# A change to a kernel

A Trainium2 kernel in raw Bass. Each change is traced through the code before it is run; then its result is given, and at the end why.

## The inputs

From the reference program:

~~~python
D_MODEL = 1024
BATCH = 1
SEQ = 1024
DEPTH = 1
DEC_BATCH = 1
DEC_SEQ = 64
PAST_LEN = 512
CHUNK = 64
D_MIX = D_MODEL
D_CONV = D_MIX // 4
D_ATT = D_MIX // 2
D_SC = D_MIX - D_CONV - D_ATT
N_HEADS_B = 8
HEAD_DIM_B = D_ATT // N_HEADS_B
CONV_A_WIDTH = 31
CONV_C_WIDTH = 3
BAND_CHUNKS = 8
BAND_PAST = BAND_CHUNKS * CHUNK
REL_CLIP = 128
N_REL = 2 * REL_CLIP + 1
N_MEM = 256
N_HEADS_X = 4
HEAD_DIM_X = D_MODEL // N_HEADS_X
D_FF = 4 * D_MODEL
EPS = 1e-6
NEG = -1e30
IN_COLS = 2 * D_CONV + 3 * D_ATT + 3 * D_SC
SPLITS = (D_CONV, 2 * D_CONV, 2 * D_CONV + D_ATT, 2 * D_CONV + 2 * D_ATT, 2 * D_CONV + 3 * D_ATT,
          2 * D_CONV + 3 * D_ATT + D_SC, 2 * D_CONV + 3 * D_ATT + 2 * D_SC)
kernel_name = 'hybrid_streaming_encoder_step'
~~~

## The kernel

This version passes the check below. Parts that the changes do not touch are left out, as marked.

~~~python
from contextlib import ExitStack
import numpy as np
import concourse.bass as bass
from concourse import mybir
F32 = mybir.dt.float32
F32R = mybir.dt.float32r
ACT = mybir.ActivationFunctionType
ALU = mybir.AluOpType
AX = mybir.AxisListType
P = 128
D = 1024
KT = D // P
SEQ, DEC = 1024, 64
NCH = 3
CH = 364
T = NCH * CH
TOK = SEQ + DEC
# ... lines 18 to 22 left out
BLK = [128 * b for b in range(8)] + [T - 128]
BC = [(0, 384, (0, 1, 2)), (384, 768, (3, 4, 5)), (768, T, (6, 7, 8))]
# ... lines 25 to 32 left out
S_MEM, S_IN, S_OUT, S_XQ, S_XO, S_UP = 0, 16, 38, 46, 54, 62
# ... lines 34 to 54 left out
        self.w_lo = sem("w_lo")
        self.zero_ready = sem("zero_ready")
        self.const_ready = sem("const_ready")
        self.pad_ready = sem("pad_ready")
        self.tile_done = sem("tile_done")
        self.tile_read = sem("tile_read")
        self.stat_done = sem("stat_done")
        self.stat_read = sem("stat_read")
        self.rc_done = sem("rc_done")
        self.bc_done = sem("bc_done")
# ... lines 65 to 84 left out
        self.state_out = sem("state_out")
        self.conv_step = sem("conv_step")
        self.uc_done = sem("uc_done")
        self.c3_done = sem("c3_done")
        self.yc_done = sem("yc_done")
        self.g_sq = sem("g_sq")
        self.g_sum = sem("g_sum")
        self.xa_sub = sem("xa_sub")
        self.xa_nrm = sem("xa_nrm")
        self.ya_sig = sem("ya_sig")
        self.ya_done = sem("ya_done")
# ... lines 96 to 100 left out
        self.rep_out = sem("rep_out")
        self.bias_in = sem("bias_in")
        self.bias_ready = sem("bias_ready")
        self.cache_in = sem("cache_in")
# ... lines 105 to 110 left out
        self.k_nrm = sem("k_nrm")
        self.v_copy = sem("v_copy")
# ... lines 113 to 189 left out
def build(nc, xT, memT, slabs, wdn, params, rbrev, ctxa, ctxc, kcT, vc, mkcT, mvc,
          o_y, o_ca, o_cc, o_k, o_v, o_kc, o_vc, o_mk, o_mv):
    ctx = ExitStack()
    with ctx:
        base = (nc.sbuf_base + 31) // 32 * 32
        TB = 4 * T
        A0, B0, Y0, W0 = base, base + 16 * TB, base + 32 * TB, base + 40 * TB
        R0 = W0 + 3 * 8192
        def at(name, shape, dt, off):
            return nc.alloc_sbuf_tensor_at(name, shape, dt, offset=off, align_bytes=16)
        def sem(name):
            return ctx.enter_context(nc.semaphore(name))
        A = [at("A_hi", [P, KT * T], F32R, A0), at("A_lo", [P, KT * T], F32R, A0 + 8 * TB)]
# ... lines 203 to 207 left out
        TT = at("square", [P, T], F32, R0)
# ... lines 209 to 211 left out
        ID = at("ident", [P, P], F32, c0)
        ONE = at("ones", [P, 2], F32, c0 + 512)
# ... lines 214 to 222 left out
        EPSC = at("eps", [P, 1], F32, c1 + 192 + 1152)
        GQ = at("gq_scaled", [P, 3], F32, c1 + 192 + 1184)
        MIN = at("neg_max", [P, 4], F32, c1 + 192 + 1216)
# ... lines 226 to 231 left out
        KV = at("mem_kv", [P, 16, NMEM], F32, B0 + 32768)
        VMN = at("mem_v", [P, 2, D], F32, B0 + 49152)
        MSUM = at("mem_sum", [P, NMEM], F32, B0 + 57344)
        RM = at("mem_rstd", [P, NMEM], F32, B0 + 60416)
        RAWM = at("w_raw_mem", [P, 2, D], F32, B0 + 61440)
        def slot(name, i, dt=F32):
            return at(name, [P, T], dt, B0 + i * TB)
        UEW = CA + SEQ + CA + DEC
        UE = at("ua_ext", [P, 2, UEW], F32, B0)
        CAW = UEW - CA
        CAV = at("conv_acc", [P, 2, CAW], F32, B0 + 9216)
        QKV = [slot(f"q_raw{j}", (14, 8, 10, 12)[j]) for j in range(4)] \
# ... lines 244 to 250 stand in the diff
            AT.append(BandOperands(
# ... lines 252 to 263 stand in the diff
        ext_d = nc.dram_tensor("bias_ext_d", [8, 768], F32, kind="Internal").ap()
        rep_d = nc.dram_tensor("bias_rep_d", [P, 8 * 768], F32, kind="Internal").ap()
        y1_d = nc.dram_tensor("y1_d", [KT, P, T], F32, kind="Internal").ap()
        OS = [at(f"o_sq{i}", [P, T], F32, A0 + i * TB) for i in range(2)]
        RAW2 = at("w_raw_b", [P, 2, D], F32, A0 + 2 * TB)
        W2 = [at("w_hi_b", [P, 2, D], F32R, A0 + 2 * TB + 8192), at("w_lo_b", [P, 2, D], F32R, A0 + 2 * TB + 16384)]
        XSQ = [at(f"xq_sq{i}", [P, T], F32, B0 + (6 + i) * TB) for i in range(2)]
        XKV = [at(f"xkv{h}", [P, 4, 512], F32, o) for h, o in
               enumerate((B0 + 10 * TB, B0 + 12 * TB, B0 + 14 * TB, A0 + 8 * TB))]
        XPT = [at(f"xpt{r}", [P, 2, 512], F32, W0 + 8192 + 4096 * r) for r in range(2)]
        XS = at("x_scores", [P, 2, 2, NMEM], F32, W0 + 16384)
# ... lines 275 to 296 left out
        def y(i):
            return Y[:, i * T:(i + 1) * T]
        Y4, Y5 = y(4), y(5)
        PS = ctx.enter_context(nc.psum_tensor("ps", [P, 8, 512], F32))
# ... lines 301 to 317 left out
        def dve_split(e, sl, par):
            e.wait_ge(s.w_hi, sl + 1)
            e.tensor_tensor(WL[:, par], RAW[:, par], WH[:, par].bitcast(F32), ALU.subtract).then_inc(s.w_lo, 1)
# ... lines 321 to 324 left out
        def dve_split_mem(e, i, q):
            e.wait_ge(s.w_hi, i * 4 + (q + 1))
            e.tensor_tensor(WL[:, q % 2], (RAW if q < 2 else RAWM)[:, q % 2], WH[:, q % 2].bitcast(F32), ALU.subtract)\
                .then_inc(s.w_lo, 1)
# ... lines 329 to 334 left out
        def pe_part(e, par, wpar, X, ks, W=None, k0=0, woff=0, first=True, last=True, kwait=None):
            wh, wl = W or (WH, WL)
            for n, k in enumerate(ks):
                if kwait is not None:
                    kwait(k)
                w = slice(woff + k * P, woff + (k + 1) * P)
                for m, (wt, xt) in enumerate(((wh, X[0]), (wh, X[1]), (wl, X[0]))):
                    for c in range(NCH):
                        col = (k0 + k) * T + c * CH
                        ins = e.matmul(PS[:, 3 * par + c, 0:CH], wt[:, wpar, w], xt[:, col:col + CH],
                                       start=(first and n == 0 and m == 0), stop=(last and n == len(ks) - 1 and m == 2))
            if last:
                ins.then_inc(s.tile_done, 1)
# ... lines 348 to 357 left out
        def pe_stat(e, cnt, pairs, rhs, bc_seen):
            if cnt.stat:
                e.wait_ge(s.stat_read, cnt.stat)
            if bc_seen:
                e.wait_ge(s.bc_used, bc_seen)
            for b, t0 in enumerate(BLK):
                for n, src in enumerate(pairs):
                    ins = e.matmul(PS[:, 6, 2 * b:2 * b + 2], src[:, t0:t0 + P], rhs[:, :],
                                   start=(n == 0), stop=(n == len(pairs) - 1))
            ins.then_inc(s.stat_done, 1)
            cnt.stat += 1
        def pe_bcast(e, cnt, src, first_wait=None, chunks=(0, 1, 2)):
# ... lines 370 to 373 left out
            for c in chunks:
# ... lines 375 to 378 left out
                if c == 1:
                    e.wait_ge(s.stat_read, cnt.stat)
# ... lines 381 to 385 left out
                ins.then_inc(s.bc_done, 1)
                cnt.bc += 1
        def act_bcast(e, cnt, dst):
            for c, (lo, hi, blocks) in enumerate(BC):
                bank = 6 if c == 1 else 7
                e.wait_ge(s.bc_done, cnt.bc + 1)
                e.activation(dst[:, lo:hi], PS[:, bank, 0:hi - lo], ACT.Copy).then_inc(s.bc_used, 1)
                cnt.bc += 1
        def act_root(e, cnt, dim):
            e.wait_ge(s.stat_done, cnt.stat + 1)
            if cnt.rc:
                e.wait_ge(s.rc_done, cnt.rc)
            e.activation(CRT[:, :], PS[:, 6, 0:18:2], ACT.Sqrt, bias=EPSC[:, :], scale=1.0 / dim)\
                .then_inc(s.stat_read, 1)
            cnt.stat += 1
            cnt.rc += 1
        def dve_recip(e, cnt):
            e.wait_ge(s.stat_read, cnt.stat + 1)
            if cnt.bc:
                e.wait_ge(s.bc_done, cnt.bc)
            e.reciprocal(CRC[:, :], CRT[:, :]).then_inc(s.rc_done, 1)
            cnt.stat += 1
            cnt.rc += 1
        N_U = 36
        def keys(n):
            b = n % 9
            tiles = min(b + 1, 5)
            cols = 576 if b == 8 else 128 * tiles
# ... lines 414 to 420 left out
        def piece(n, p):
            tiles = keys(n)[0]
            w = 256 * min(2, tiles - 2 * p)
# ... lines 424 to 430 left out
        ITEM_B = {1: 6, 2: 1, 3: 7, 4: 4, 5: 8}
        YA_UNIT = (29, 30, 31)
# ... lines 433 to 438 stand in the diff
                return [(j - 1, 11)] if j else []
            if x is None or (x < 9 and j == 3):
                return []
# ... lines 442 to 451 stand in the diff
            ITEM[0, x] = len(ITEM) + 1
        for n in range(N_U):
            for it in items_a(n) + items_b(n):
                ITEM[it] = len(ITEM) + 1
        ITEM[3, 11] = len(ITEM) + 1
        assert len(ITEM) == N_ITEM + 3
        def score_cols(n, h):
            cols = keys(n)[1]
            c0 = 0 if h == 0 else 1024 - max(0, cols - 512)
            return PS[:, 0:3].rearrange("p a b -> p (a b)")[:, c0:c0 + cols], c0
# ... lines 462 to 634 left out
        def _(g):
            for k in range(KT):
# ... lines 637 to 642 left out
                if k == 0:
                    g.memset(ID[:, :], 0.0).then_inc(s.zero_ready, 1)
# ... lines 645 to 658 left out
            g.wait_ge(s.stat_done, 3)
# ... lines 660 to 668 left out
            g.tensor_scalar(BX[:, :], BX[:, :], -1.0, 0.0, ALU.mult, ALU.add).then_inc(s.bx_done, 1)
# ... lines 670 to 672 left out
            g.dma_start(rep_d, bass.AP(ext_d.tensor, 0, [[0, P], [1, 8 * 768]])).then_inc(s.rep_out, 16)
# ... lines 674 to 677 left out
            g.dma_start(o_ca[0].rearrange("i p n -> p i n"), UE[:, :, SEQ:SEQ + CA]).then_inc(s.state_out, 16)
            g.dma_start(o_ca[1].rearrange("i p n -> p i n"), UE[:, :, UEW - CA:UEW]).then_inc(s.state_out, 16)
            for i in range(2):
                g.wait_ge(s.uc_done, 2 * i + 2)
                g.dma_start(o_cc[0, i], y(i)[:, SEQ:SEQ + CC]).then_inc(s.state_out, 16)
                g.dma_start(o_cc[1, i], y(i)[:, T - CC:T]).then_inc(s.state_out, 16)
# ... lines 684 to 691 stand in the diff
                    g.wait_ge(s.bias_in, 16 * j)
                g.dma_start(BIAS[j % 2][:, :, :], bass.AP(rep_d.tensor, 2 * j * 768 + 127,
                                                          [[8 * 768 - 1, P], [768, 2], [1, 640]])).then_inc(s.bias_in, 16)
                g.wait_ge(s.bias_in, 16 * (j + 1))
                g.memset(BIAS[j % 2][0:64, :, 576:640], BIG).then_inc(s.bias_ready, 1)
                g.wait_ge(s.bias_ready, 2 * j + 1)
                g.memset(BIAS[j % 2][64:128, :, 0:64], BIG).then_inc(s.bias_ready, 1)
            def load_cache(j):
                if j == 0:
                    g.wait_ge(s.stat_done, 14)
                if j >= 2:
# ... lines 703 to 715 stand in the diff
            for k in range(KT):
                if k:
                    g.wait_ge(s.x2_in, 16 * k)
                g.dma_start(y(k), xT[k]).then_inc(s.x2_in, 16)
            for k in range(KT):
                g.wait_ge(s.tile_read, S_OUT + k + 1)
# ... lines 722 to 730 left out
            for m in range(KT):
                g.wait_ge(s.tile_read, S_XO + m + 1)
# ... lines 733 to 804 left out
        def _(e):
# ... lines 806 to 821 left out
            e.activation(MSQ[:, :, :], MR[:, :, :], ACT.Square).then_inc(s.mem_sq, 1)
# ... lines 823 to 828 left out
            e.wait_ge(s.stat_done, 1)
            e.wait_ge(s.const_ready, 6)
            e.activation(CKR[:, 0:2], PS[:, 6, 0:4:2], ACT.Sqrt, bias=EPSC[:, :], scale=1.0 / D)\
                .then_inc(s.stat_read, 1)
            cnt.stat += 1
            e.wait_ge(s.bc_done, 1)
# ... lines 835 to 838 left out
            e.activation(TT[:, :], y(0), ACT.Square).then_inc(s.sq_done, 1)
            def mem_pair(i, ii, q):
# ... lines 841 to 844 left out
                e.activation(TT[:, :], Y[:, bass.ds(i * T, T)], ACT.Square).then_inc(s.sq_done, 1)
# ... lines 846 to 849 left out
            e.wait_ge(s.tile_read, 8)
            e.activation(MSQ[:, :, :], KV[:, 0:8], ACT.Square).then_inc(s.kq_sq, 1)
# ... lines 852 to 857 left out
            e.wait_ge(s.stat_done, cnt.stat + 1)
            e.activation(CKR[:, :], PS[:, 6, 0:16:2], ACT.Sqrt, bias=EPSC[:, :], scale=1.0 / 256)\
                .then_inc(s.stat_read, 1)
            cnt.stat += 1
            win_split(1)
            def sigmoid(i):
                e.wait_ge(s.tile_read, S_IN + 2 + 2 * i)
# ... lines 865 to 868 left out
                e.activation(VMN[:, n // 2, (n % 2) * 512:(n % 2) * 512 + 512], PS[:, 6 + n % 2, :], ACT.Copy)\
                    .then_inc(s.mv_cp, 1)
# ... lines 871 to 893 stand in the diff
                b0, b1 = (0, 6) if part == 0 else (6, 9)
                e.wait_ge(s.bc_done, N_ACT_BC + (ITEM[j + 1, 5] if j < 3 else ITEM[2, 11]))
                e.wait_ge(s.rec_done, 2 * j + part + 1)
                e.activation(RX[:, b0:b1], EREC[:, 9 * j + b0:9 * j + b1].unsqueeze(3).to_broadcast([P, b1 - b0, 2, 64]),
                             ACT.Copy).then_inc(s.rx_ready, 1)
# ... lines 899 to 905 stand in the diff
                    act_bcast(e, cnt, BCC)
                if 11 <= i <= 18:
                    j = i - 11
                    e.wait_ge(s.tile_read, S_IN + 10 + j + 1)
                    e.wait_ge(s.stat_done, cnt.stat)
                    e.activation(TT[:, :], QKV[j][:, :], ACT.Square).then_inc(s.qk_sq, 1)
                    e.wait_ge(s.stat_done, cnt.stat + 1)
                    e.activation(CQR[:, j].rearrange("p b e -> p (b e)"), PS[:, 6, 0:18], ACT.Sqrt,
                                 bias=EPSC[:, :], scale=1.0 / 64).then_inc(s.stat_read, 1)
                    cnt.stat += 1
                if i == 19:
                    e.wait_ge(s.stat_done, cnt.stat + 1)
# ... lines 918 to 933 stand in the diff
                if i == 6:
                    rec_heads(j - 1, 0)
# ... lines 936 to 939 left out
                if i == 1:
                    rstd_heads(j, 0)
                if i == 3:
                    rstd_heads(j, 1)
            def exps(n):
                _, cols, _ = keys(n)
# ... lines 946 to 952 stand in the diff
                e.wait_ge(s.pv_done, 2 * n + 2)
                q0, c0_, w = (P * b, 0, P) if b < 8 else (SEQ, 64, 64)
# ... lines 955 to 961 left out
            def o_square(i):
                e.wait_ge(s.pad_ready, 9)
# ... lines 964 to 966 left out
                e.activation(OS[min(i, 1)][:, :], y(2 + i), ACT.Square).then_inc(s.o_sq, 1)
            def b_hi(k):
                e.wait_ge(s.kv_out, 128)
                e.wait_ge(s.v_copy, 16)
                if k >= 6:
                    e.wait_ge(s.gn_done, 2)
                elif k < 2:
                    e.wait_ge(s.bc_used, N_ACT_BC + 3)
# ... lines 975 to 981 stand in the diff
                if n + 1 < N_U:
                    exps(n + 1)
# ... lines 984 to 1011 left out
            def residual(t0, i, par, norm, acc0):
                m = i * 2 + par
                e.wait_ge(s.tile_read, m + (t0 + 1))
# ... lines 1015 to 1019 left out
                e.activation(TT[:, :], Y[:, bass.ds(m * T, T)], ACT.Square).then_inc(s.sq_done, 1)
# ... lines 1021 to 1036 left out
            for i in range(8):
# ... lines 1038 to 1043 left out
                if i % 2:
                    for k in range(2):
                        e.wait_ge(s.tile_read, S_XQ + 2 * h + k + 1)
                        if h:
                            e.wait_ge(s.stat_done, cnt.stat)
                        e.activation(XSQ[k][:, :], y(2 * h + k), ACT.Square).then_inc(s.xs_sq, 1)
# ... lines 1050 to 1066 left out
            for u in range(N_XU):
                q, last = xgroup(u)
# ... lines 1069 to 1174 left out
        def _(e):
# ... lines 1176 to 1234 left out
            def evac(i, dst):
                e.wait_ge(s.tile_done, S_IN + i + 1)
                e.wait_ge(s.bc_used, 4)
                e.tensor_tensor(chunks(dst), ps_tile(i % 2), chunks(RSTD[:, :]), ALU.mult).then_inc(s.tile_read, 1)
# ... lines 1239 to 1248 left out
            e.wait_ge(s.stat_read, cnt.stat + 1)
            e.reciprocal(CKC[:, :], CKR[:, :]).then_inc(s.ck_rc, 1)
            cnt.stat += 1
            e.memset(UE[:, :, 0:CA], 0.0).then_inc(s.pad_ready, 1)
            win_split(1)
            evac(1, y(3))
            e.wait_ge(s.tile_read, S_MEM + 8)
# ... lines 1256 to 1261 left out
            def glu(i):
                e.wait_ge(s.sig_done, i + 1)
                e.wait_ge(s.tile_read, S_IN + 1 + 2 * i)
                if i == 0:
                    e.wait_ge(s.stat_done, 3)
# ... lines 1267 to 1277 left out
            def conv_taps(n):
                for _ in range(n):
                    j, h = divmod(tap[0], 2)
                    w = par_col("conv_a_w", 2 * j + h)
                    if tap[0] == 0:
                        e.wait_ge(s.ue_done, 4)
                        e.wait_ge(s.ctx_in, 48)
                        e.wait_ge(s.pad_ready, 5)
                    if j == 0:
                        e.tensor_scalar(CAV[:, h], UE[:, h, j:j + CAW], w, par_col("conv_a_b", h), ALU.mult, ALU.add)\
                            .then_inc(s.conv_step, 1)
                    elif j < CA:
                        e.wait_ge(s.conv_step, tap[0] - 1)
                        e.scalar_tensor_tensor(CAV[:, h], UE[:, h, j:j + CAW], w, CAV[:, h], ALU.mult, ALU.add)\
                            .then_inc(s.conv_step, 1)
                    else:
                        e.wait_ge(s.conv_step, tap[0] - 1 if h == 0 else tap[0])
                        if h == 0:
                            e.wait_ge(s.state_out, 16 * 6)
                            e.wait_ge(s.c3_done, 6)
                        for lo, n_, src in ((0, SEQ, 0), (SEQ, DEC, SEQ + CA)):
                            e.scalar_tensor_tensor(y(h)[:, lo:lo + n_], UE[:, h, j + src:j + src + n_], w,
                                                   CAV[:, h, src:src + n_], ALU.mult, ALU.add)\
                                .then_inc(s.conv_step, 1)
                    tap[0] += 1
            def conv_c(i, out):
                for j in range(3):
                    w = par_col("conv_c_w", 2 * j + i)
                    src = y(i)[:, j:j + T - CC]
                    if j == 0:
                        e.wait_ge(s.uc_done, 2 * i + 2)
                        e.wait_ge(s.ctx_in, 48)
                        e.wait_ge(s.pad_ready, 5)
                        e.tensor_scalar(out[:, 0:T - CC], src, w, None, ALU.mult).then_inc(s.c3_done, 1)
                    else:
                        e.wait_ge(s.c3_done, 3 * i + j)
                        e.scalar_tensor_tensor(out[:, 0:T - CC], src, w, out[:, 0:T - CC], ALU.mult, ALU.add)\
# ... lines 1315 to 1325 stand in the diff
                    e.tensor_scalar(GQ[:, 1:3], PAR[:, _cols["xq_norm"]:_cols["xq_norm"] + 2], -0.0625, None, ALU.mult)\
                        .then_inc(s.gq_ready, 1)
                if i in (4, 7):
                    c = (i - 4) // 3
                    e.wait_ge(s.ue_done, 4)
                    evac(i, y(4) if c == 0 else y(2))
                elif i in (5, 8):
                    c = (i - 5) // 3
                    a, b = (y(4), y(5)) if c == 0 else (y(2), y(3))
                    evac(i, b)
                    e.wait_ge(s.tile_read, S_IN + i + 1)
# ... lines 1337 to 1340 left out
                elif i in (6, 9):
# ... lines 1342 to 1345 left out
                    e.wait_ge(s.tile_read, S_IN + i + 1)
                    e.wait_ge(s.c3_done, 3 * c + 3)
                    e.tensor_tensor(y(6 + c)[:, 0:SEQ], b[:, 0:SEQ], a[:, 0:SEQ], ALU.mult).then_inc(s.yc_done, 1)
                    e.tensor_tensor(y(6 + c)[:, SEQ:TOK], b[:, SEQ:TOK], a[:, SEQ + CC:T - CC], ALU.mult)\
                        .then_inc(s.yc_done, 1)
# ... lines 1351 to 1354 left out
                if i == 10:
                    e.wait_ge(s.yc_done, 4)
# ... lines 1357 to 1368 left out
                if i == 19:
                    cnt.stat += 1
                    cnt.bc += 3
                    for h in range(2):
                        e.wait_ge(s.bc_used, cnt.bc)
                        e.tensor_tensor(y(h), y(h), BCM[:, :], ALU.subtract).then_inc(s.xa_sub, 1)
                    group_sum(1)
                if i == 20:
                    dve_recip(e, cnt)
                    cnt.bc += 3
                    for h in range(2):
                        e.wait_ge(s.bc_used, cnt.bc)
                        e.wait_ge(s.xa_sub, 2)
                        e.scalar_tensor_tensor(y(h), y(h), par_col("ln_a_g", h), BCV[:, :], ALU.mult, ALU.mult)\
                            .then_inc(s.xa_nrm, 1)
                    for h in range(2):
# ... lines 1385 to 1393 stand in the diff
                e.scalar_tensor_tensor(dst[:, lo:hi], dst[:, lo:hi], gain, PS[:, bank, 0:hi - lo],
                                       ALU.mult, ALU.mult).then_inc(done, 1)
            def v_copy(j, c):
# ... lines 1397 to 1399 left out
                e.wait_ge(s.bc_done, cnt.bc + 1)
                if j >= 2:
                    e.wait_ge(s.pv_done, 18 * (j - 1))
                e.tensor_copy(r.V[:, 3 * c:3 * c + nb], PS[:, bank, 0:nb * P].rearrange("p (b n) -> p b n", n=P))\
                    .then_inc(s.v_copy, 1)
                if c == 2:
                    e.tensor_copy(r.V[0:64, 8], PS[0:64, bank, 256:384]).then_inc(s.v_copy, 1)
            def item(j, x):
                assert cnt.bc - N_DVE_BC + 1 == ITEM[j, x]
                if j == 4:
                    ya_norm(x)
                elif x < 3:
                    heads_nrm(QKV[j], GQ[:, 0:1], s.q_nrm, x, item_bank(j, x))
                elif x < 6:
                    heads_nrm(QKV[4 + j], par_col("k_norm"), s.k_nrm, x - 3, item_bank(j, x))
                elif x < 9:
                    v_copy(j, x - 6)
                else:
                    o_divide(j, x - 9)
                cnt.bc += 1
            N_DVE_BC = cnt.bc
            def biased(n):
                _, cols, off = keys(n)
                j = n // 9
                e.wait_ge(s.bias_ready, 2 * j + 2)
                e.wait_ge(s.s_done, S_CUM[n + 1])
                if n >= 2:
                    e.wait_ge(s.t_done, CUM[n - 1])
# ... lines 1428 to 1434 stand in the diff
                e.wait_ge(s.exp_done, 2 * (9 * j + b1))
                e.reciprocal(EREC[:, 9 * j + b0:9 * j + b1].rearrange("p b h -> p (b h)"),
                             ESUM[:, 9 * j + b0:9 * j + b1].rearrange("p b h -> p (b h)")).then_inc(s.rec_done, 1)
            def o_divide(j, c):
                lo, hi, blocks = BC[c]
                hi = min(hi, TOK)
                e.wait_ge(s.o_used, 9 * j + blocks[-1] + 1)
                e.wait_ge(s.bc_done, cnt.bc + 1)
                e.tensor_tensor(y(2 + j)[:, lo:hi], y(2 + j)[:, lo:hi], PS[:, 3, 0:hi - lo], ALU.mult).then_inc(s.o_div, 1)
            def pt_copy(n):
                for p in range(1, pieces(n)):
                    rows, w = piece(n, p)
                    e.wait_ge(s.t_done, CUM[n] + p + 1)
# ... lines 1448 to 1457 stand in the diff
                e.wait_ge(s.o_sum, i - 1)
                e.tensor_tensor(OS[0][:, :], OS[0][:, :], OS[1][:, :], ALU.add).then_inc(s.o_sum, 1)
            def b_lo(n, k):
# ... lines 1461 to 1466 left out
            def ya_norm(c):
                lo, hi, _ = BC[c]
                e.wait_ge(s.bc_done, cnt.bc + 1)
                for h in range(2):
                    ins = e.scalar_tensor_tensor(y(h)[:, lo:hi], y(h)[:, lo:hi], par_col("out_norm", h),
# ... lines 1472 to 1481 stand in the diff
                if n % 9 == 8:
                    exp_recip(n // 9, 6, 9)
                pt_copy(n)
                for j, x in items_a(n):
                    item(j, x)
                if n + 2 < N_U:
# ... lines 1488 to 1493 stand in the diff
                    b_lo(0, 6)
                if n == 31:
# ... lines 1496 to 1498 left out
                if n in (33, 34):
                    dve_split2(e, S_OUT + n - 33, n - 33)
            b_lo(2, 0)
            item(3, 11)
# ... lines 1503 to 1518 left out
            def residual(t0, i, par, norm, src_in, acc0):
                m = i * 2 + par
                e.wait_ge(s.tile_done, m + (t0 + 1))
                e.wait_ge(src_in, m * 16 + 16)
                ym = Y[:, bass.ds(m * T, T)]
                e.tensor_tensor(chunks(ym), ps_tile(par), chunks(ym), ALU.add).then_inc(s.tile_read, 1)
                e.wait_ge(s.a_hi, m + (acc0 + 1))
                e.wait_ge(s.tile_read, m + (t0 + 1))
# ... lines 1527 to 1531 left out
                e.tensor_tensor(ACC[:, :], ACC[:, :], TT[:, :], ALU.add).then_inc(s.acc_done, 1)
# ... lines 1533 to 1539 left out
            def xevac(i):
# ... lines 1541 to 1544 left out
                e.tensor_tensor(chunks(y(i)), ps_tile(i % 2), chunks(RSTD[:, :]), ALU.mult).then_inc(s.tile_read, 1)
            def xq_nrm(h, chunks):
                e.wait_ge(s.xs_sq, 2 * h + 2)
                for c in chunks:
                    lo, hi, _ = BC[c]
                    e.wait_ge(s.bc_done, cnt.bc + 1)
                    if c == 0:
                        e.wait_ge(s.tile_read, S_XQ + 2 * h + 2)
# ... lines 1553 to 1615 left out
            for u in range(N_XU):
# ... lines 1617 to 1620 left out
                q, last = xgroup(u)
# ... lines 1622 to 1802 left out
        def _(e):
# ... lines 1804 to 1821 left out
            ins.then_inc(s.stat_done, 1)
# ... lines 1823 to 1826 left out
            ins.then_inc(s.bc_done, 1)
            cnt.bc += 1
            e.wait_ge(s.w_lo, 2)
            mem_tile(1)
            with e.Fori(1, 8) as i:
                for par in range(2):
                    e.wait_ge(s.w_lo, i * 2 + par + 1)
                    e.wait_ge(s.tile_read, i * 2 + par - 1)
                    mem_tile(par)
            def win_tile(i):
                e.wait_ge(s.w_lo, S_IN + i + 1)
                e.wait_ge(s.tile_read, S_IN + i - 1)
                pe_tile(e, i % 2, i % 2, A, kwait=(lambda k: e.wait_ge(s.a_lo, k + 1)) if i == 0 else None)
# ... lines 1840 to 1848 left out
            e.wait_ge(s.w_lo, S_IN + 2)
            e.wait_ge(s.tile_read, S_IN)
# ... lines 1851 to 1861 left out
            ins.then_inc(s.stat_done, 1)
            cnt.stat += 1
            e.wait_ge(s.w_lo, S_IN + 3)
            e.wait_ge(s.tile_read, S_IN + 1)
            half_tile(0, 2, A)
            e.wait_ge(s.ck_rc, 2)
            e.wait_ge(s.stat_read, cnt.stat)
            for h in range(4):
                for b in range(2):
                    c = 2 * h + b
                    ins = e.transpose(PS[:, 6 + h // 2, (c % 4) * P:(c % 4 + 1) * P],
                                      CKC[:, c:c + 1].to_broadcast([P, P]), ID[:, :])
                if h % 2:
                    ins.then_inc(s.mk_bc, 1)
            half_tile(1, 2, A)
            for n in range(4):
# ... lines 1878 to 1881 left out
                for f in range(4):
                    ins = e.transpose(PS[:, 6 + n % 2, f * P:(f + 1) * P],
# ... lines 1884 to 1890 stand in the diff
                if i == 11:
                    e.wait_ge(s.g_sum, 1)
                    pe_stat(e, cnt, (TT[:, :],), ONE, cnt.bc)
                if 12 <= i <= 19:
                    j = i - 12
                    e.wait_ge(s.qk_sq, j + 1)
                    pe_stat(e, cnt, (TT[:, :],), SEL, cnt.bc)
                if i == 12:
                    n_rc += 1
                    pe_bcast(e, cnt, crc, rc_wait(n_rc))
                if i == 19:
                    e.wait_ge(s.conv_step, 64)
                    pe_stat(e, cnt, (y(0), y(1)), ONE, cnt.bc)
                    st = cnt.stat
                    pe_bcast(e, cnt, lambda b: CRT[:, b:b + 1].to_broadcast([P, P]), lambda: e.wait_ge(s.stat_read, st))
                if i == 20:
                    e.wait_ge(s.g_sum, 2)
# ... lines 1908 to 1917 stand in the diff
                    e.wait_ge(s.bc_used, N_PE_BC + x + 1)
                elif which < 2:
                    e.wait_ge((s.q_nrm, s.k_nrm)[which], 3 * j + c + 1)
                elif which == 2:
                    e.wait_ge(s.v_copy, 4 * j + c + (2 if c == 2 else 1))
                else:
                    e.wait_ge(s.o_div, 3 * j + c + 1)
            def item(j, x):
                which, c = divmod(x, 3)
                bank = item_bank(j, x)
                if last[bank]:
                    consumed(*last[bank])
                elif bank == 7:
                    e.wait_ge(s.bc_used, cnt.bc)
                elif bank == 6:
                    e.wait_ge(s.bc_used, cnt.bc - 2)
                    e.wait_ge(s.stat_read, cnt.stat)
                if j == 4:
                    e.wait_ge(s.rc_done, n_rc)
                    for b in BC[c][2]:
                        t0 = BLK[b] - BC[c][0]
                        ins = e.transpose(PS[:, bank, t0:t0 + P], crc(b), ID[:, :])
                    ins.then_inc(s.bc_done, 1)
                    cnt.bc += 1
                    last[bank] = (j, x)
                    return
                if which == 2:
                    for b in range(3 * c, 3 * c + 3):
                        w = P if b < 8 else 64
                        ins = e.transpose(PS[0:w, bank, (b % 3) * P:(b % 3 + 1) * P],
# ... lines 1948 to 1954 stand in the diff
                ins.then_inc(s.bc_done, 1)
                cnt.bc += 1
                last[bank] = (j, x)
            last = {3: None, 6: None, 7: None}
            N_PE_BC = cnt.bc
            def scores(n):
                j, b = divmod(n, 9)
                r, Q, K = AT[j % 2], QKV[j], QKV[4 + j]
                tiles, cols, _ = keys(n)
                if b in (0, 3, 6):
                    e.wait_ge(s.q_nrm, 3 * j + b // 3 + 1)
                    e.wait_ge(s.k_nrm, 3 * j + b // 3 + 1)
                if b == 8:
                    e.wait_ge(s.cache_in, 32 * (j + 1))
                if n:
                    e.wait_ge(s.ttr_done, 2 * n)
                q0 = P * b if b < 8 else TOK - P
                if b < 8:
                    k0 = P * max(0, b - 4)
                    tail = cols - 512
                    M = [(K, k0, min(512, cols), 0), (K, k0 + max(0, tail), min(512, cols), max(0, tail))]
                    X = [(K, k0 + 512, tail, 512), (K, k0, tail, 0)]
                else:
                    tail = 64
                    M = [(r.KC, 0, 512, 0), (r.KC, 64, 448, 64)]
                    X = [(K, SEQ, 64, 512), (r.KC, 0, 64, 0)]
                def part(h, op):
                    keys_, k, w, c = op
                    rows = slice(64 * h, 64 * h + 64)
                    return e.matmul(score_cols(n, h)[0][:, c:c + w], Q[rows, q0:q0 + P], keys_[rows, k:k + w],
                                    start=True, stop=True)
                if tail <= 0:
                    for h in range(2):
                        part(h, M[h]).then_inc(s.s_done, 1)
                    return
                part(1, M[1])
                if b == 8:
                    part(1, (K, SEQ, 64, 512))
                part(0, X[0]).then_inc(s.s_done, 1)
                part(0, M[0]).then_inc(s.s_done, 1)
                e.wait_ge(s.s_done, S_CUM[n] + 1)
                part(1, X[1]).then_inc(s.s_done, 1)
            def transposes(n):
                tiles, cols, _ = keys(n)
                for p in range(pieces(n)):
                    if n and p == 0:
                        e.wait_ge(s.pt_act, n)
                    elif n and CUM_D[n]:
                        e.wait_ge(s.pt_dve, CUM_D[n - 1] + min(p, pieces(n - 1) - 1))
                    if p == 2 and last[6]:
                        consumed(*last[6])
                        last[6] = None
                    for h in range(2):
                        e.wait_ge(s.exp_done, 2 * n + h + 1)
# ... lines 2009 to 2015 stand in the diff
                r = AT[j % 2]
                tiles, cols, _ = keys(n)
                if b == 0:
                    e.wait_ge(s.v_copy, 4 * j + 4)
                if n:
                    e.wait_ge(s.o_used, n)
                for kt in range(tiles):
                    if kt == 0:
                        e.wait_ge(s.pt_act, n + 1)
                    elif kt % 2 == 0:
                        e.wait_ge(s.pt_dve, CUM_D[n] + kt // 2)
                    w = min(P, cols - kt * P)
                    if b < 8:
                        lhs = r.V[:, max(0, b - 4) + kt]
                    else:
                        lhs = r.VC[:, kt] if kt < 4 else r.V[0:w, 8]
                    rhs = PT[n % 2][0:w, kt] if kt < 4 else PT5[n % 2][0:w, :]
                    for h in range(2):
                        rows = slice(64 * h, 64 * h + 64)
                        ins = e.matmul(PS[rows, 7, 0:P], lhs[:, rows], rhs[:, h * P:(h + 1) * P],
# ... lines 2036 to 2046 stand in the diff
                    values(n - 1)
                for j, x in items_a(n):
                    item(j, x)
                if n + 2 < N_U:
                    scores(n + 2)
                for j, x in items_b(n):
                    item(j, x)
            values(N_U - 1)
            item(3, 11)
            cnt.other = N_ITEM
            order = K_AC + K_O
            def out_part(i, ks):
                e.wait_ge(s.w_lo, S_OUT + i + 1)
                pe_part(e, i, i, B, ks, W=W2, first=ks[0] == order[0], last=ks[-1] == order[-1],
                        kwait=lambda k: e.wait_ge(s.b_lo, order.index(k) + 1))
# ... lines 2062 to 2067 left out
            pe_bcast(e, cnt, crc, rc_wait(n_rc))
# ... lines 2069 to 2072 left out
            with e.Fori(1, 4) as i:
                for par in range(2):
                    e.wait_ge(s.w_lo, i * 2 + (S_OUT + par + 1))
                    e.wait_ge(s.tile_read, i * 2 + (S_OUT + par - 1))
                    pe_tile(e, par, par, B)
            def xq_tile(i):
                e.wait_ge(s.w_lo, S_XQ + i + 1)
                e.wait_ge(s.tile_read, S_XQ + i - 1)
                pe_tile(e, i % 2, i % 2, A, kwait=(lambda k: e.wait_ge(s.a_lo, 9 + k)) if i == 0 else None)
# ... lines 2082 to 2089 left out
            e.wait_ge(s.w_lo, S_XQ + 2)
            e.wait_ge(s.tile_read, S_XQ)
            half_tile(0, 1, A)
            pe_bcast(e, cnt, crc, rc_wait(n_rc))
            half_tile(1, 1, A)
            N_BC_X = cnt.bc
            for h in range(3):
# ... lines 2097 to 2102 left out
                pe_bcast(e, cnt, crc, rc_wait(n_rc), chunks=(0, 1))
# ... lines 2104 to 2152 left out
            for u in range(N_XU):
# ... lines 2154 to 2164 left out
                q, last = xgroup(u)
# ... lines 2166 to 2267 left out
def layout(inp):
# ... lines 2269 to 2278 left out
    def cols(v):
        return v.reshape(-1, P).T
    par = np.concatenate([
        cols(f("norm_mix")[0]), cols(f("norm_x")[0]), cols(f("norm_ff")[0]), cols(f("norm_mem")[0]),
        cols(f("out_norm")[0]), cols(f("ln_a_g")[0]), cols(f("ln_a_b")[0]), cols(f("conv_a_b")[0]),
        cols(f("conv_a_w")[0]), cols(f("conv_c_w")[0]), cols(np.tile(f("q_norm")[0], 2)),
        cols(np.tile(f("k_norm")[0], 2)), cols(f("xq_norm")[0]), cols(f("xk_norm")[0])], axis=1)
# ... lines 2286 to 2316 left out
~~~

## The check

Each version is built for the chip and then run in the instruction-level simulator with its race detector on. The run must end, and the outputs must be finite and agree with the reference within bounds. A version can fail by a data race, a semaphore race, a deadlock, NaN or inf, wrong values, a read of memory that it has not written, or a refusal by the build. The simulator fills memory that was never written with NaN and refuses most reads of bytes that still belong to an earlier tile.

## Change 1, to the kernel above

~~~diff
--- before.py
+++ after.py
@@ -244,7 +244,7 @@
             + [slot(f"k_raw{j}", (15, 9, 11, 13)[j]) for j in range(4)] \
             + [slot(f"v_raw{j}", 7 - j) for j in range(4)]
         BCC, BCM, BCV = slot("bc_c", 6), slot("bc_mean", 4), slot("bc_var", 0)
-        SGM = [slot("sig0", 2), slot("sig1", 3)]
+        SGM = [at("sig0", [P, T], F32, B0 + 9488), at("sig1", [P, T], F32, B0 + 9488 + TB)]
         AT = []
         for r in range(2):
             o = A0 + 8 * r * TB
@@ -252,12 +252,13 @@
                 V=at(f"v{r}", [P, 9, P], F32, o + 4 * TB),
                 KC=at(f"kc{r}", [P, 512], F32, o + 4 * TB + 9216),
                 VC=at(f"vc{r}", [P, 4, P], F32, o + 4 * TB + 13312)))
-        SS = [at(f"scores{r}", [P, 2, 640], F32, B0 + 5120 * r) for r in range(2)]
-        BIAS = [at("bias0", [P, 2, 640], F32, B0 + 10240), at("bias1", [P, 2, 640], F32, W0 + 18432)]
+        SS = [[at(f"scores{r}{h}", [P, 640], F32, B0 + o) for h, o in enumerate(offs)]
+              for r, offs in enumerate(((9488, 12048), (14608, 0)))]
+        BIAS = [at("bias0", [P, 2, 640], F32, B0 + TB), at("bias1", [P, 2, 640], F32, W0 + 18432)]
         PT = [at(f"pt{r}", [P, 4, 256], F32, W0 + 5120 * r) for r in range(2)]
         PT5 = [at(f"pt5{r}", [P, 256], F32, W0 + 5120 * r + 4096) for r in range(2)]
         RX = at("rstd_heads", [P, 9, 2, 64], F32, R0)
-        RX0 = at("rstd_heads_q0", [P, 9, 2, 64], F32, B0 + 4128)
+        RX0 = [at(f"rstd_heads_{n}0", [P, 9, 2, 64], F32, Y0 + 3 * TB + o) for n, o in (("q", 0), ("k", 4608))]
         ESUM = at("exp_sums", [P, 36, 2], F32, c1 + 192)
         EREC = at("exp_recs", [P, 36, 2], F32, c1 + 192 + 288)
         BX = at("bias_ext", [8, 768], F32, B0 + 5 * TB)
@@ -433,6 +434,8 @@
         def items_a(n):
             j, i = divmod(n, 9)
             x = ITEM_A.get(i)
+            if n in LATE_ITEMS:
+                return [(0, z) for z in LATE_ITEMS[n]]
             if n in YA_UNIT:
                 return [(4, n - YA_UNIT[0])]
             if x == -1:
@@ -442,10 +445,13 @@
             return [(j if x >= 9 else j + 1, x)]
         def items_b(n):
             j, i = divmod(n, 9)
+            if n == 0:
+                return [(0, 5)]
             return [(j + 1, ITEM_B[i])] if i in ITEM_B and j < 3 else []
-        FIRST_ITEMS = (0, 3, 1, 2, 4, 5, 6, 7, 8)
+        FIRST_ITEMS = (0, 3, 1, 4, 6)
+        LATE_ITEMS = {0: (2,), 1: (7,), 6: (8,)}
         def item_bank(j, x):
-            return 3 if j or x >= 9 else 7 - FIRST_ITEMS.index(x) % 2
+            return 7 - FIRST_ITEMS.index(x) % 2 if j == 0 and x in FIRST_ITEMS else 3
         N_ITEM = 48
         ITEM = {}
         for x in FIRST_ITEMS:
@@ -684,8 +690,10 @@
             def load_bias(j):
                 if j >= 2:
                     g.wait_ge(s.ttr_done, 18 * (j - 1))
+                elif j == 0:
+                    g.wait_ge(s.conv_step, 64)
+                    g.wait_ge(s.state_out, 96)
                 else:
-                    g.wait_ge(s.ya_done, 2)
                     g.wait_ge(s.w_lo, S_OUT)
                     g.wait_ge(s.tile_done, S_OUT)
                 if j >= 1:
@@ -703,13 +711,15 @@
                     g.wait_ge(s.pv_done, 18 * (j - 1))
                 g.dma_start(AT[j % 2].KC[:, :], kcT[j]).then_inc(s.cache_in, 16)
                 g.dma_start(AT[j % 2].VC[:, :, :], vc[:, :, j * P:(j + 1) * P].rearrange("a p n -> p a n")).then_inc(s.cache_in, 16)
+            g.wait_ge(s.rep_out, 16)
+            load_bias(0)
             g.wait_ge(s.tile_read, S_IN + 22)
             for j in range(4):
                 g.dma_start(o_v[j], QKV[8 + j][:, 512:TOK]).then_inc(s.kv_out, 16)
-            g.wait_ge(s.rep_out, 16)
             for j in range(4):
                 load_cache(j)
-                load_bias(j)
+                if j:
+                    load_bias(j)
                 g.wait_ge(s.k_nrm, 3 * j + 3)
                 g.dma_start(o_k[j], QKV[4 + j][:, 512:TOK]).then_inc(s.kv_out, 16)
             g.wait_ge(s.b_lo, 8)
@@ -871,23 +881,23 @@
             win_split(2)
             win_split(3)
             sigmoid(1)
-            def group_sq(tiles, ready, cnt_ready):
+            def group_sq(tiles, ready, cnt_ready, other):
                 e.wait_ge(ready, cnt_ready)
                 e.wait_ge(s.stat_done, cnt.stat)
                 e.activation(TT[:, :], tiles[0], ACT.Square).then_inc(s.g_sq, 1)
-                e.activation(Y4, tiles[1], ACT.Square).then_inc(s.g_sq, 1)
+                e.activation(other, tiles[1], ACT.Square).then_inc(s.g_sq, 1)
             def rstd_heads(j, which):
-                if j == 0 and which == 0:
+                if j == 0:
                     e.wait_ge(s.cq_rc, 1)
-                    e.wait_ge(s.xa_nrm, 2)
-                elif j == 0:
+                    e.wait_ge(s.g_sum, 1)
+                elif j == 1 and which == 0:
                     e.wait_ge(s.stat_done, 14)
                     e.wait_ge(s.tile_read, S_OUT)
                 elif which == 0:
-                    e.wait_ge(s.bc_done, N_ACT_BC + (ITEM[j - 2, 11] if j > 1 else ITEM[0, 5]))
+                    e.wait_ge(s.bc_done, N_ACT_BC + ITEM[j - 2, 11])
                 else:
                     e.wait_ge(s.bc_done, N_ACT_BC + ITEM[j, 2])
-                e.activation((RX0 if j == which == 0 else RX)[:, :, :, :],
+                e.activation((RX if j else RX0[which])[:, :, :, :],
                              CQC[:, j + 4 * which].unsqueeze(3).to_broadcast([P, 9, 2, 64]), ACT.Copy)\
                     .then_inc(s.rx_ready, 1)
             def rec_heads(j, part):
@@ -899,7 +909,7 @@
             for i in range(4, 22):
                 win_split(i)
                 if i == 10:
-                    group_sq((y(6), y(7)), s.yc_done, 4)
+                    group_sq((y(6), y(7)), s.yc_done, 4, y(4))
                 if i == 11:
                     act_root(e, cnt, 256)
                 if i == 12:
@@ -918,16 +928,17 @@
                     e.activation(CRT[:, :], PS[:, 6, 0:18:2], ACT.Copy, scale=1.0 / 256).then_inc(s.stat_read, 1)
                     cnt.stat += 1
                     act_bcast(e, cnt, BCM)
-                    group_sq((y(0), y(1)), s.xa_sub, 2)
+                    group_sq((y(0), y(1)), s.xa_sub, 2, y(2))
                 if i == 20:
+                    rstd_heads(0, 0)
+                    rstd_heads(0, 1)
                     act_root(e, cnt, 256)
                     act_bcast(e, cnt, BCV)
                     for h in range(2):
                         e.wait_ge(s.xa_nrm, h + 1)
                         e.activation(SGM[h][:, :], y(h), ACT.Sigmoid, bias=par_col("ln_a_b", h)).then_inc(s.ya_sig, 1)
-                    group_sq((y(0), y(1)), s.ya_done, 2)
+                    group_sq((y(0), y(1)), s.ya_done, 2, y(2))
                 if i == 21:
-                    rstd_heads(0, 0)
                     act_root(e, cnt, 256)
             def prepare(n):
                 j, i = n // 9 + 1, n % 9
@@ -946,7 +957,7 @@
                 for h in range(2):
                     e.wait_ge(s.ttr_done, 2 * n + h + 1)
                     m = 2 * (n % 2) + h
-                    e.activation(SS[n % 2][:, h, 0:cols], SS[n % 2][:, h, 0:cols], ACT.Exp, bias=MIN[:, m:m + 1],
+                    e.activation(SS[n % 2][h][:, 0:cols], SS[n % 2][h][:, 0:cols], ACT.Exp, bias=MIN[:, m:m + 1],
                                  scale=-1.0, accum_out=ESUM[:, n, h:h + 1]).then_inc(s.exp_done, 1)
             def o_out(n):
                 j, b = divmod(n, 9)
@@ -975,7 +986,6 @@
                 e.activation(B[0][:, k * T:(k + 1) * T], y(k), ACT.Copy).then_inc(s.b_hi, 1)
             N_ACT_BC = cnt.bc
             cnt.bc += N_ITEM + 3
-            rstd_heads(0, 1)
             exps(0)
             for n in range(N_U):
                 pt_copy(n)
@@ -1315,11 +1325,11 @@
                             .then_inc(s.c3_done, 1)
             def group_sum(n):
                 e.wait_ge(s.g_sq, 2 * n + 2)
-                e.tensor_tensor(TT[:, :], TT[:, :], Y4, ALU.add).then_inc(s.g_sum, 1)
-            for i in range(4, 22):
+                e.tensor_tensor(TT[:, :], TT[:, :], y(2) if n else y(4), ALU.add).then_inc(s.g_sum, 1)
+            for i in range(4, 21):
                 win_split(i)
-                if i == 21:
-                    e.wait_ge(s.stat_read, 13)
+                if i == 20:
+                    e.wait_ge(s.stat_read, 12)
                     e.reciprocal(CQC[:, :, :, :].rearrange("p j b e -> p (j b e)"),
                                  CQR[:, :, :, :].rearrange("p j b e -> p (j b e)")).then_inc(s.cq_rc, 1)
                     e.tensor_scalar(GQ[:, 0:1], par_col("q_norm"), -0.125, None, ALU.mult).then_inc(s.gq_ready, 1)
@@ -1385,9 +1395,6 @@
                         e.wait_ge(s.ya_sig, h + 1)
                         e.scalar_tensor_tensor(y(h), y(h), par_col("ln_a_b", h), SGM[h][:, :], ALU.add, ALU.mult)\
                             .then_inc(s.ya_done, 1)
-                    group_sum(2)
-                if i == 21:
-                    dve_recip(e, cnt)
             def heads_nrm(dst, gain, done, c, bank):
                 lo, hi, _ = BC[c]
                 e.wait_ge(s.bc_done, cnt.bc + 1)
@@ -1428,7 +1435,7 @@
                 for h in range(2):
                     m = 2 * (n % 2) + h
                     e.tensor_tensor_reduce(
-                        out=SS[n % 2][:, h, 0:cols], in0=score_cols(n, h)[0],
+                        out=SS[n % 2][h][:, 0:cols], in0=score_cols(n, h)[0],
                         in1=BIAS[j % 2][:, h, off:off + cols], scale=1.0, scalar=3e38, op0=ALU.add, op1=ALU.min,
                         accum_out=MIN[:, m:m + 1]).then_inc(s.ttr_done, 1)
             def exp_recip(j, b0, b1):
@@ -1448,10 +1455,6 @@
                     if n >= 2:
                         e.wait_ge(s.pv_done, 2 * (n - 1))
                     e.tensor_copy(pt_piece(n, p), PS[0:rows, 4 + p, 0:w]).then_inc(s.pt_dve, 1)
-            e.wait_ge(s.g_sum, 3)
-            e.wait_ge(s.stat_done, 14)
-            for i in range(2, 6):
-                e.memset(y(i)[:, TOK:T], 0.0).then_inc(s.pad_ready, 1)
             e.wait_ge(s.gq_ready, 2)
             def o_add(i):
                 e.wait_ge(s.o_sq, i + 1)
@@ -1472,10 +1475,15 @@
                                                  PS[:, 3, 0:hi - lo], ALU.mult, ALU.mult)
                 ins.then_inc(s.bc_used, 1)
             e.wait_ge(s.ya_done, 2)
-            for n, x in enumerate(FIRST_ITEMS):
+            item(0, 0)
+            item(0, 3)
+            group_sum(2)
+            biased(0)
+            evac(21, QKV[11][:, :])
+            biased(1)
+            dve_recip(e, cnt)
+            for x in FIRST_ITEMS[2:]:
                 item(0, x)
-                if n in (1, 3):
-                    biased(n // 2)
             for n in range(N_U):
                 if n % 9 == 6:
                     exp_recip(n // 9, 0, 6)
@@ -1488,6 +1496,10 @@
                     biased(n + 2)
                 for j, x in items_b(n):
                     item(j, x)
+                if n == 4:
+                    e.wait_ge(s.bc_done, N_DVE_BC + ITEM[0, 5])
+                    for i in range(2, 6):
+                        e.memset(y(i)[:, TOK:T], 0.0).then_inc(s.pad_ready, 1)
                 if n == 29:
                     o_add(1)
                 if n == 30:
@@ -1884,7 +1896,7 @@
                                       KV[:, 8 + 4 * (n % 2) + f, (n // 2) * P:(n // 2 + 1) * P], ID[:, :])
                 ins.then_inc(s.mv_tr, 1)
             n_rc = 1
-            for i in range(3, 22):
+            for i in range(3, 21):
                 win_tile(i)
                 if i == 4:
                     e.wait_ge(s.mv_cp, 4)
@@ -1908,10 +1920,6 @@
                     pe_stat(e, cnt, (TT[:, :],), ONE, cnt.bc)
                     n_rc += 1
                     pe_bcast(e, cnt, crc, rc_wait(n_rc))
-                if i == 21:
-                    e.wait_ge(s.g_sum, 3)
-                    pe_stat(e, cnt, (TT[:, :],), ONE, cnt.bc)
-                    n_rc += 1
             def consumed(j, x):
                 which, c = divmod(x, 3)
                 if j == 4:
@@ -1948,7 +1956,7 @@
                                           QKV[8 + j][:, b * P:b * P + w], ID[:, :])
                 else:
                     e.wait_ge(s.rx_ready, RXN[j, which if which < 2 else 3 if c == 2 else 2])
-                    rx = RX0 if j == which == 0 else RX
+                    rx = RX0[which] if j == 0 and which < 2 else RX
                     for b in (BC[c][2] if c < 2 or which < 3 else (8, 6, 7)):
                         t0 = (BLK[b] if which < 3 else P * b if b < 8 else TOK - P) - BC[c][0]
                         ins = e.transpose(PS[:, bank, t0:t0 + P], rx[:, b].rearrange("p e d -> p (e d)"), ID[:, :])
@@ -2009,7 +2017,7 @@
                         for kt in range(2 * p, min(2 * p + 2, tiles)):
                             w = min(P, cols - kt * P)
                             t0 = (kt % 2) * 256 + h * P
-                            ins = e.transpose(PS[0:w, 4 + p, t0:t0 + P], SS[n % 2][:, h, kt * P:kt * P + w], ID[:, :])
+                            ins = e.transpose(PS[0:w, 4 + p, t0:t0 + P], SS[n % 2][h][:, kt * P:kt * P + w], ID[:, :])
                     ins.then_inc(s.t_done, 1)
             def values(n):
                 j, b = divmod(n, 9)
@@ -2036,11 +2044,25 @@
                                        start=(kt == 0), stop=(kt == tiles - 1))
                         if kt == tiles - 1:
                             ins.then_inc(s.pv_done, 1)
-            for n, x in enumerate(FIRST_ITEMS):
+            e.wait_ge(s.w_lo, S_OUT)
+            e.wait_ge(s.tile_read, S_OUT - 2)
+            pe_part(e, 1, 1, A, range(4), last=False)
+            item(0, 0)
+            item(0, 3)
+            pe_part(e, 1, 1, A, (4, 5), first=False, last=False)
+            e.wait_ge(s.g_sum, 3)
+            e.wait_ge(s.k_nrm, 1)
+            pe_stat(e, cnt, (TT[:, :],), ONE, N_PE_BC)
+            n_rc += 1
+            e.wait_ge(s.tile_read, S_OUT - 1)
+            scores(0)
+            pe_part(e, 1, 1, A, (6, 7), first=False)
+            scores(1)
+            for x in FIRST_ITEMS[2:]:
+                if x == 4:
+                    e.wait_ge(s.stat_read, cnt.stat)
                 item(0, x)
-                if n in (1, 3):
-                    e.wait_ge(s.tile_read, S_OUT)
-                    scores(n // 2)
+            e.wait_ge(s.tile_read, S_OUT)
             for n in range(N_U):
                 transposes(n)
                 if n:
~~~

### Trace

1. Hunks in order.
 - SGM moves from slots 2 and 3 to B0+9488 and B0+9488+TB, with TB = 4·1092 = 4368.
 - SS becomes four 2560-byte tiles at 9488, 12048, 14608 and 0. BIAS[0] moves to B0+4368 (to 9488). RX0 becomes two 4608-byte tiles at Y0+3TB.
 - `items_a`/`items_b` gain LATE_ITEMS and (0,5) at n=0. FIRST_ITEMS shrinks to (0,3,1,4,6).
 - Pool: `load_bias(0)` runs early, on `conv_step` 64 and `state_out` 96.
 - ACT: `group_sq` gains `other`; `rstd_heads(0,·)` moves to i==20; `rstd_heads(0,1)` leaves the attention prologue.
 - DVE: the loop stops at 20, `cq_rc` now waits for `stat_read` 12, `evac(21)` is explicit, the pad memsets move to n==4.
 - PE: the loop stops at 20, tile 21 is split with `pe_part`, the third group statistic sits inside it.

2. SBUF map in region B0. CAV occupies B0+9216 for 2·CAW·4 bytes. With CA=30, UEW = 30+1024+30+64 = 1148 and CAW = 1118, so CAV ends at 9216+8944 = 18160. UE ends at 9184. SGM covers 9488 to 18224, SS 9488 to 17168 plus 0 to 2560, BIAS[0] 4368 to 9488. QKV slots start at slot 4 (v_raw3 = 7−3 = 4), byte 17472. SGM's 18224 overruns slot 4 by 752 bytes. Slot 4 is also BCM, and later v_raw3, which is QKV[11].

3. Is BCM live when SGM[1] is written? BCM is written at i==19 by `act_bcast(e, cnt, BCM)` and read by DVE's `xa_sub`. SGM[1] is written after `e.wait_ge(s.xa_nrm, h + 1)`, which follows `xa_sub` on DVE. BCM is dead. CAV's last read is conv tap 61, before `xa_sub`. Closed.

4. QKV[11] is written by `evac(21, QKV[11][:, :])` on DVE, after `e.wait_ge(s.ya_done, 2)`. SGM[1]'s last reader is the `ya_done` instruction. The write is ordered after it. SS: `biased(0)` writes 9488 to 14608 over SGM after `ya_done` 2; `biased(1)` writes 14608 to 17168 and 0 to 2560. The latter lies in UE and in BCV, slot 0, 0 to 4368. BCV's last reader is `xa_nrm`, earlier on DVE and waited through `ya_sig`. UE's conv reads are done; its `state_out` DMAs (o_ca) read UE. DVE waited `state_out` 96 at the last tap. Closed.

5. BIAS[0] at 4368 to 9488 overlaps UE (to 9184) and CAV's first 272 bytes. Pool waits `conv_step` 64: 62 taps plus two more for the split last taps give 64. `state_out` 96 is six DMAs. BCV ends at 4368, where BIAS[0] starts. SGM starts at 9488, where BIAS[0] ends. BX at B0+5TB = 21840 is untouched.

6. Does early `load_bias(0)` lead to a cycle? It waits on `conv_step` 64, reached by DVE before i==19's PE statistic, and on `rep_out`. For j=0 it no longer waits `ya_done`. Pool's later order only changes by moving this up. `tile_read` S_IN+22 follows from `evac(21)`, which follows `biased(0)`, which needs `bias_ready` 2. Pool issues that before its S_IN+22 wait, so there is no cycle there.

7. RX0 at Y0+3TB takes 9216 bytes: y(3), y(4) and 480 bytes of y(5). Written at i==20 after `cq_rc` 1 and `g_sum` 1. Who else uses y(3..5)? y(4), y(5) hold conv_c data for c=0, y(2), y(3) for c=1; their last reads are `yc_done` 4. `g_sum` 1 comes after `group_sq`, which waited `yc_done` 4, and it also reads y(4). The second and third squares go to y(2), which RX0 avoids. Readers: PE items 0..5 of j=0. The `state_out` DMAs read y(0), y(1). The pads write y(2..5)[TOK:T], and y(3) columns TOK on overlap RX0.

8. DVE at n==4 waits `bc_done` N_DVE_BC+ITEM[0,5]. Are PE's items 2 and 5 done by then? FIRST_ITEMS number 1 to 5; n=0 gives (0,2)=6, then items_b (0,5)=7. After 7, RX0 is dead. The y(2) pad comes after `group_sum(2)` on DVE, which reads y(2). But attention output `o_out(n)` on ACT writes y(2+j) columns q0.. from n=0: y(2) only up to TOK for j=0, y(3) from n=9. For j=1, ACT writing y(3) at n=9 needs `pv_done`, after PE's items. Could items of j=0 reading RX0 be outrun? PE issues item (0,5) at n=0, before `values(9)`, in program order, with MATMULs completing in order as the Trainium skill's TensorE page states. Closed.

9. `pad_ready` count: consumers wait 5 at conv and 9 in `o_square`. The increments still total 4. `o_square` comes late, near n=29. Closed.

10. ITEM check: items_a(0) returns [(0,2)], n=1 [(0,7)], n=6 [(0,8)]. This override precedes the use of the ITEM_A lookup, so does it drop an ITEM_A entry? The ITEM_A definition is left out, but `assert len(ITEM) == N_ITEM + 3` with N_ITEM=48 tests totals: 51. Only j=0 at n=0,1,6 can be displaced. j=0 items number 9 (5+3+1), as before. ITEM_B at n=0 has no key 0, so nothing is lost there. In `items_a`, `x < 9 and j == 3` means j=0..2 each supply next-pair items; ITEM_B has five of nine (6,1,7,4,8), ITEM_A supplies 0,3,2,5 plus 9,10,11. The printed `-1` case returns `[(j - 1, 11)] if j else []`, so for j=0 it was empty. The i=1 and 6 keys of ITEM_A are not printed; the heads order suggests i=2,4,5,7,8 and others. The unseen dictionary cannot be resolved here.

11. Bank of (0,2): 3, since it is not in FIRST_ITEMS. PS bank 3 at that moment: par 1 of `pe_part` writes banks 3 to 5. `evac(21)` reads bank 3. PE waits `tile_read` S_OUT (=S_IN+22) before the n loop. `transposes` use 4+p, also behind that wait. `scores(0)`/`scores(1)` use banks 0 to 2, and `e.wait_ge(s.tile_read, S_OUT - 1)` covers tile 20 (par 0).

12. Does item (0,0), before `tile_read` S_OUT−1, clash? It uses bank 7, and (0,3) bank 6. `last[7]` is None, so it waits `bc_used` cnt.bc; bank 6 waits `stat_read` cnt.stat. PE's cnt.stat excludes the third group there. ACT: at i==21 `act_root` waits `stat_done` 14, which PE posts after (0,3) is consumed through `k_nrm` 1. `pe_stat` writes bank 6 after `k_nrm` 1: correct. Item x=1 takes bank 7, x=4 bank 6 with `stat_read` waited explicitly, x=6 bank 7.

13. DVE order: items 0 and 3, `group_sum(2)`, `biased(0)`, `evac(21)`, `biased(1)`, `dve_recip`. PE order: half tile, item 0, item 3, more tile, statistic, `scores(0)`, rest of tile, `scores(1)`. `biased(0)` needs scores(0), whose PE predecessors need `g_sum` 3 and `k_nrm` 1 only. scores(0) also waits `q_nrm` 1, `k_nrm` 1. scores(1) waits `ttr_done` 2, from `biased(0)`. `dve_recip` waits `stat_read` cnt.stat+1, ACT's act_root at i==21, and `bc_done` cnt.bc, i.e. two items already done. No cycle.

14. `win_split(21)`: ACT still runs i to 21. DVE's loop stops at 20. `win_split(i)` at DVE i probably prepares tile i+1 or i+2: `win_split(1)` precedes `evac(1)` and `win_tile(i)` waits `w_lo` S_IN+i+1. If DVE's `win_split(i)` produced only slab i, slab 21's low half would be missing and PE's `e.wait_ge(s.w_lo, S_OUT)` would hang; its body is left out. Before `evac(1)` only `win_split(1)` is visible, and `win_split(2)`, `win_split(3)` then 4.. on ACT match i to i+1 or more, possibly with a guard at 21. PE needs tile i+1's weights while tile i runs, so a look-ahead body is consistent with i=20 making slab 21.

15. `cq_rc` at DVE i==20 waits `stat_read` 12. Statistics: 1 mem, 2, then 3 before glu; g1 at PE i=11 is the 4th; heads i=12..19 are 5 to 12; mean 13; variance 14... The pass code used 13 at i=21, and third group needs stat_done 14, so the 14th is the variance or the third group. With `load_cache` waiting `stat_done` 14 and the third group last, counts are 2 before g1: g1=3, heads=4..11, mean=12, var=13, third=14. So 12 includes the mean, and heads are covered. DVE waits it at i==20, after `group_sum(1)`; mean's `stat_read` came at i=19. ACT's `rstd_heads(0,·)` at i==20 waits `cq_rc`, posted early in DVE's i==20, before its `dve_recip`. No cycle.

16. RX for j=1: `rstd_heads(1,0)` waits `stat_done` 14 and `tile_read` S_OUT before writing RX at R0, shared with TT. TT's last reader is the third `pe_stat` (14) and no earlier RX use exists, since j=0 uses RX0. `rx_ready` counts stay in ACT order: (0,0),(0,1), then `prepare`. RXN is left out, but the order is unchanged.

17. `group_sq` third call: TT rewritten after `stat_done` cnt.stat, y(2) rewritten after `ya_done` 2, which follows `group_sum(1)` on DVE, and TT's earlier reader is the variance statistic. `load_cache(0)` writes A-region tiles after `stat_done` 14. AT[0] is at A0+…: this is A_hi. The statistic now precedes the last part, `pe_part(e, 1, 1, A, (6, 7), ...)`, so `stat_done` 14 no longer means A is fully read. Pool, however, reaches load_cache after `tile_read` S_IN+22, which is after tile 21. ACT's first `pt_copy` writes W0, behind PE's transposes. Closed. v tiles (A0+4TB) are written by DVE's v_copy (0,6), after `evac(21)`. Closed.

18. Weights: PT at W0 and BIAS[1] at W0+18432 wait on `tile_done` S_OUT or on PE transposes issued after `tile_read` S_OUT. EXP on SS[0] before that touches only B0 and the small `MIN` and `ESUM` tiles, not W0. Its second tile at 12048 to 14608 and SGM are ordered by `ttr_done`.

19. Weighing. The riskiest new access is RX0 over y(3..5), closed by `g_sum` 1 before it and by `bc_done` ITEM[0,5] before the pads; the next is SGM[1] reaching 752 bytes into slot 4, closed by `ya_done` 2 before `evac(21)`. The remaining doubt is the unprinted `win_split` body and ITEM_A keys. The forecast is that the version passes.

Verdict before the run: it passes the check (chance of passing: 71 in 100).

### Result

The version deadlocked.

~~~text
DeadlockException: Deadlock detected!
simulate(): machine quiescent with 7 timeline(s) still parked — deadlock:
  Core 0: PE waits for DVE, DVE waits for PE.
  The program has branches, so an instruction said to be still to come may never run.
  Core 0: PE is stuck at I-8811 (EventSemaphore, just before kernel.py:2043): v_copy (Sem168) is 1 and must be >= 4. DVE I-4199 (TensorCopy, kernel.py:1410) would add 1, but DVE is stuck at it; 14 more instructions would add to it.
  Core 0: DVE is stuck at I-4199 (TensorCopy, kernel.py:1410): bc_done (Sem120) is 20 and must be >= 21. PE I-8817 (Matmult, kernel.py:1955) would add 1, but comes 5 instructions after I-8811, where PE is stuck; 64 more instructions would add to it.
  Core 0: ACT is stuck at I-1669 (Activation, kernel.py:966): pv_done (Sem177) is 0 and must be >= 2. PE I-8812 (Matmult, kernel.py:2043) would add 1, but comes 1 instruction after I-8811, where PE is stuck; 71 more instructions would add to it.
  Core 0: PL is stuck at I-769 (DMACopy, kernel.py:724): k_nrm (Sem167) is 3 and must be >= 6. DVE I-4238 (TensorScalarPtr, kernel.py:1401) would add 1, but comes 29 instructions after I-4199, where DVE is stuck; 8 more instructions would add to it.
  Core 0: SP is stuck at I-264 (EventSemaphore, just before kernel.py:567): pv_done (Sem177) is 0 and must be >= 54. PE I-8812 (Matmult, kernel.py:2043) would add 1, but comes 1 instruction after I-8811, where PE is stuck; 71 more instructions would add to it.
~~~

## Trying a fix

PE is stuck in `values(0)`, at `e.wait_ge(s.v_copy, 4 * j + 4)`, with `v_copy` at 1. DVE waits for `bc_done` 21 in item (0,7), which PE issues after that wait. At n=1 PE runs `values(n - 1)` before `items_a(n)`, so `LATE_ITEMS = {0: (2,), 1: (7,), 6: (8,)}` leaves three of the four counts behind it. Weakening that wait alone would not do: (1,6), (1,7), (1,8) run at n=1, 3, 5, before (0,8), while `consumed` expects pair 0's four counts first. After (1,6), `v_copy` would be 3 where `consumed(1, 6)` asks for 5. A repair must issue (0,7) and (0,8) before `values(0)` and before (1,6). Placing both at n=0 does so on PE, DVE and in `ITEM`, and keeps them deferred beyond `scores(1)`.

~~~diff
--- before.py
+++ after.py
@@ -450,5 +450,5 @@
             return [(j + 1, ITEM_B[i])] if i in ITEM_B and j < 3 else []
         FIRST_ITEMS = (0, 3, 1, 4, 6)
-        LATE_ITEMS = {0: (2,), 1: (7,), 6: (8,)}
+        LATE_ITEMS = {0: (2, 7, 8)}
         def item_bank(j, x):
             return 7 - FIRST_ITEMS.index(x) % 2 if j == 0 and x in FIRST_ITEMS else 3
~~~

At n=0 both engines take items 2, 7, 8, then 5, all in bank 3. `v_copy` reaches 4 before `values(0)`, which also protects bank 7 after (0,6). `ITEM` still holds 51 keys: the earlier build met that assertion, so keys 1 and 6 displaced nothing unique. The remaining risk is a hidden second fault, likeliest in the left-out timing of `b_hi` against the moved `SS` tiles, or in `RXN`. Passing is more likely than not. Chance of passing: 72 in 100.

The patched version failed with a semaphore race.

~~~text
SemaphoreRace: PE (I-9033) waits for semaphore $160 cache_in >= 32, which can be met by Pool (I-754) (incremented it to 16), Pool (I-755) (incremented it to 32) and also by Pool (I-758) (incremented it to 48), Pool (I-759) (incremented it to 64): on hardware the wait may pass after either.
~~~

### A second try, on top of the first

The first deadlock is gone, and a fault it hid now shows. PE waits at `b == 8` for `cache_in` 32. `load_cache(0)` makes 16 and 32, `load_cache(1)` 48 and 64, and nothing orders the latter after the former or after PE's wait, which comes only with `scores(8)` at n=6. Before change 1, `load_bias(0)` stood between the two loads and waited for `bias_in` 16 from a later DMA of the same queue. That semaphore's strongly ordered writes, which the Trainium skill's DMA page describes, put `cache_in` 32 before it. Moving `load_bias(0)` ahead of `load_cache(0)` removed this. A repair must supply a direct Pool wait for the 32·j counts already issued before pair j's loads. Inside `load_cache` it covers every later pair without undoing the early bias load.

~~~diff
--- before.py
+++ after.py
@@ -710,4 +710,6 @@
                 if j >= 2:
                     g.wait_ge(s.pv_done, 18 * (j - 1))
+                if j:
+                    g.wait_ge(s.cache_in, 32 * j)
                 g.dma_start(AT[j % 2].KC[:, :], kcT[j]).then_inc(s.cache_in, 16)
                 g.dma_start(AT[j % 2].VC[:, :, :], vc[:, :, j * P:(j + 1) * P].rearrange("a p n -> p a n")).then_inc(s.cache_in, 16)
~~~

Counts 48 and 64 now follow 32, and the same holds for later pairs. The wait asks only for DMAs already issued on Pool, so it cannot close a cycle, and no uncounted increment can reach it. `bias_ready` 3 still follows `biased(0)` through `k_nrm` 3. The remaining risk is a further fault past n=6, mainly the left-out `b_hi` ordering against the moved `SS` tiles. Passing is somewhat more likely than not. Chance of passing: 70 in 100.

The patched version passed the check.

The pass confirms both edits together. On Pool, the added wait orders each pair's cache loads. The two edits together cure both faults; the patched version was not run on a chip. The first try's "A repair must issue (0,7) and (0,8) before `values(0)`" is too strong: block 0 reads only V tile 0, so a per-block wait in `values`, together with counts in `consumed` that follow the new order of the items, was another place to mend. The second try's "A repair must supply a direct Pool wait" is too strong as well: ordering the loads of pair 1 after PE's wait for `cache_in` 32, or leaving another wait between the loads that implies 32, would also keep the rule. Only pair 1 needed the new wait: `load_cache(2)` and `load_cache(3)` still come after a `load_bias` that waits for `bias_in`. The patch gives up spreading those items to n=1 and n=6.

## Why change 1 failed

Rule, from the code: a wait can only be met by work that precedes it or does not depend on it. Before the change all nine items of pair 0 preceded the loop, so the full count that `values` asks for was there at its first trip. A chip would hang too: the Trainium skill's page on hangs names unsatisfiable semaphore waits as a cause.

Second rule, for DMA increments such as those of `cache_in`: an increment that a wait does not count must be ordered after the wait or after the increments that it counted.

The trace in hindsight. Step 10 tested the moved items only by number ("j=0 items number 9 (5+3+1), as before"), assuming that position did not matter. Step 13 looked for a cycle only in the prologue before the n loop. No step traced PE's n=1 trip, where `values(n - 1)` stands before `for j, x in items_a(n)`. The second deadlock, which the order of change 1 would meet at the wait after (1,6) if only the wait in `values` were weakened, was derived from the code and not run; the patched version does not have it, since (0,8) now precedes (1,6).

Step 6 asked only whether the early `load_bias(0)` closes a cycle. It did not ask what its old place between `load_cache(0)` and `load_cache(1)` had ordered, which is where the race came from.

The address arithmetic of steps 2 to 5 and 7 recounts correctly; it was simply not where the faults lay. Step 15 did settle on a wrong count, without bearing on either fault: `glu` at i == 0 waits for `stat_done` 3, and the first group statistic depends on that work, so three statistics precede it and the step's first numbering held (heads 5 to 12, mean 13, variance 14). The third group is then the 15th, and the 14 that steps 12, 16 and 17 take for it is the variance. Step 13's "need `g_sum` 3 and `k_nrm` 1 only" is also false, since PE waits for `tile_read` S_OUT - 1, among others, before `scores(0)`; this too bears on neither fault.

To carry over. When work items are moved later in a loop, add up each cumulative semaphore at every wait that counts those items, at the trip where the wait first runs, and check that the items still come in the order the counts assume. When a block that contains a wait is moved, list what that wait ordered at its old place.
